# Reordering of the second layer's interleaved work, with a new score-bank layout, softmax normalisation split and per-block V transposes in the windowed attention

A Trainium2 kernel in Tile, reviewed for correctness before it was run.

## The reference

~~~python
import math
import jax
import jax.numpy as jnp
from jax import lax
import numpy as np
D_MODEL = 1024
BATCH = 1
SEQ = 512
DEPTH = 2
DEC_BATCH = 8
DEC_SEQ = 1
PAST_LEN = 1024
PAGE_SIZE = 128
N_A = DEPTH // 2
N_B = DEPTH - N_A
MEM_TOKENS = 256
MEM_HEADS = 4
MEM_W = D_MODEL // 4
MEM_HD = MEM_W // MEM_HEADS
MIX_MAIN = D_MODEL - MEM_W
RET_HEADS = 6
RET_HD = MIX_MAIN // RET_HEADS
RET_CHUNK = 128
SWA_HEADS = 12
SWA_KV_HEADS = 4
SWA_HD = MIX_MAIN // SWA_HEADS
WINDOW = 128
D_FF = 4 * D_MODEL
EPS = 1e-6
kernel_name = 'yoco_retention_swa_sink_memory_decoder'
F32 = jnp.float32
def rmsnorm(x, g):
    xf = x.astype(F32)
    y = xf * lax.rsqrt(jnp.mean(xf * xf, axis=-1, keepdims=True) + EPS)
    return (y * g.astype(F32)).astype(x.dtype)
def sq_relu_mlp(x, g, w_up, w_down):
    h = rmsnorm(x, g) @ w_up
    return jnp.square(jax.nn.relu(h)) @ w_down
def head_groupnorm(o):
    mu = jnp.mean(o, axis=-1, keepdims=True)
    var = jnp.mean(jnp.square(o - mu), axis=-1, keepdims=True)
    return (o - mu) * lax.rsqrt(var + EPS)
def retention_log_decay():
    return jnp.asarray(np.log1p(-(2.0 ** (-5.0 - np.arange(RET_HEADS)))), F32)
def alibi_slopes(n):
    def pow2(m):
        start = 2.0 ** (-8.0 / m)
        return [start ** (i + 1) for i in range(m)]
    if math.log2(n).is_integer():
        s = pow2(n)
    else:
        c = 2 ** int(math.floor(math.log2(n)))
        s = pow2(c) + pow2(2 * c)[0::2][: n - c]
    return np.asarray(s, np.float32)
def retention(q, k, v, s0):
    b, L, h, dk = q.shape
    dv = v.shape[-1]
    c = math.gcd(L, RET_CHUNK)
    n = L // c
    log_g = retention_log_decay()
    qf = q.astype(F32).reshape(b, n, c, h, dk)
    kf = (k.astype(F32) * dk ** -0.5).reshape(b, n, c, h, dk)
    vf = v.astype(F32).reshape(b, n, c, h, dv)
    idx = jnp.arange(c, dtype=F32)
    diff = idx[:, None] - idx[None, :]
    decay = jnp.where(diff >= 0, jnp.exp(jnp.maximum(diff, 0.0)[None] * log_g[:, None, None]), 0.0)
    scores = jnp.einsum('bnqhd,bnkhd->bnhqk', qf, kf) * decay
    inner = jnp.einsum('bnhqk,bnkhe->bnqhe', scores, vf)
    w_k = jnp.exp((c - 1.0 - idx)[:, None] * log_g[None, :])
    kv_chunk = jnp.einsum('bnkhd,bnkhe->bnhde', kf * w_k[:, :, None], vf)
    g_c = jnp.exp(c * log_g)[:, None, None]
    def step(s, kvc):
        return g_c * s + kvc, s
    s_last, s_prev = lax.scan(step, s0.astype(F32), jnp.moveaxis(kv_chunk, 1, 0))
    s_prev = jnp.moveaxis(s_prev, 0, 1)
    w_q = jnp.exp((idx + 1.0)[:, None] * log_g[None, :])
    cross = jnp.einsum('bnqhd,bnhde->bnqhe', qf * w_q[:, :, None], s_prev)
    return (inner + cross).reshape(b, L, h, dv), s_last
def memory_kv(mem, g, w):
    b, m, _ = mem.shape
    k, v = jnp.split(rmsnorm(mem, g) @ w, 2, axis=-1)
    return k.reshape(b, m, MEM_HEADS, MEM_HD), v.reshape(b, m, MEM_HEADS, MEM_HD)
def memory_attention(q, mk, mv):
    s = jnp.einsum('blhd,bmhd->bhlm', q.astype(F32), mk.astype(F32)) * MEM_HD ** -0.5
    p = jax.nn.softmax(s, axis=-1)
    return jnp.einsum('bhlm,bmhd->blhd', p, mv.astype(F32)).astype(q.dtype)
def sink_softmax(s, sink):
    m = jnp.maximum(jnp.max(s, axis=-1, keepdims=True), sink)
    e = jnp.exp(s - m)
    return e / (jnp.sum(e, axis=-1, keepdims=True) + jnp.exp(sink - m))
def windowed_sink_attention(q, k, v, qpos, kpos, sinks):
    g, r, hd = q.shape[3:]
    slopes = jnp.asarray(alibi_slopes(g * r)).reshape(g, r)
    dist = qpos[:, :, None] - kpos[:, None, :]
    valid = (kpos[:, None, :] >= 0) & (dist >= 0) & (dist <= WINDOW)
    s = jnp.einsum('bnqgrd,bnkgd->bngrqk', q.astype(F32), k.astype(F32)) * hd ** -0.5
    s = s - slopes[None, None, :, :, None, None] * dist.astype(F32)[None, :, None, None]
    s = jnp.where(valid[None, :, None, None], s, -jnp.inf)
    sink = sinks.astype(F32).reshape(g, r)[None, None, :, :, None, None]
    p = sink_softmax(s, sink)
    return jnp.einsum('bngrqk,bnkgd->bnqgrd', p, v.astype(F32)).astype(q.dtype)
def window_attention_prompt(q, k, v, sinks):
    b, s_len, hq, hd = q.shape
    hkv = k.shape[2]
    nb = s_len // WINDOW
    qb = q.reshape(b, nb, WINDOW, hkv, hq // hkv, hd)
    kb = k.reshape(b, nb, WINDOW, hkv, hd)
    vb = v.reshape(b, nb, WINDOW, hkv, hd)
    shift = lambda t: jnp.concatenate([jnp.zeros_like(t[:, :1]), t[:, :-1]], axis=1)
    kk = jnp.concatenate([shift(kb), kb], axis=2)
    vv = jnp.concatenate([shift(vb), vb], axis=2)
    start = jnp.arange(nb)[:, None] * WINDOW
    qpos = start + jnp.arange(WINDOW)[None, :]
    kpos = start - WINDOW + jnp.arange(2 * WINDOW)[None, :]
    o = windowed_sink_attention(qb, kk, vv, qpos, kpos, sinks)
    return o.reshape(b, s_len, hq, hd)
def window_attention_decode(q, k_ctx, v_ctx, sinks):
    b, L, hq, hd = q.shape
    hkv = k_ctx.shape[2]
    qpos = (PAST_LEN + jnp.arange(L))[None, :]
    kpos = (PAST_LEN - WINDOW + jnp.arange(WINDOW + L))[None, :]
    o = windowed_sink_attention(q.reshape(b, 1, L, hkv, hq // hkv, hd), k_ctx[:, None], v_ctx[:, None], qpos, kpos, sinks)
    return o.reshape(b, L, hq, hd)
def retention_layer(x, mem_k, mem_v, s0, g_mix, w_in, w_out, g_mlp, w_up, w_down):
    b, L, _ = x.shape
    proj = rmsnorm(x, g_mix) @ w_in
    q, k, v, gate, q_mem = jnp.split(proj, [MIX_MAIN, 2 * MIX_MAIN, 3 * MIX_MAIN, 4 * MIX_MAIN], axis=-1)
    hs = lambda t: t.reshape(b, L, RET_HEADS, RET_HD)
    o_ret, s_new = retention(hs(q), hs(k), hs(v), s0)
    o_ret = (jax.nn.silu(gate.astype(F32)) * head_groupnorm(o_ret).reshape(b, L, MIX_MAIN)).astype(x.dtype)
    o_mem = memory_attention(q_mem.reshape(b, L, MEM_HEADS, MEM_HD), mem_k, mem_v).reshape(b, L, MEM_W)
    x = x + jnp.concatenate([o_ret, o_mem], axis=-1) @ w_out
    return x + sq_relu_mlp(x, g_mlp, w_up, w_down), s_new
def window_layer(x, k_ctx, v_ctx, decode, mem_k, mem_v, sinks, g_mix, w_in, w_out, g_mlp, w_up, w_down):
    b, L, _ = x.shape
    proj = rmsnorm(x, g_mix) @ w_in
    q, q_mem = jnp.split(proj, [MIX_MAIN], axis=-1)
    q = q.reshape(b, L, SWA_HEADS, SWA_HD)
    attn = window_attention_decode if decode else window_attention_prompt
    o_swa = attn(q, k_ctx, v_ctx, sinks).reshape(b, L, MIX_MAIN)
    o_mem = memory_attention(q_mem.reshape(b, L, MEM_HEADS, MEM_HD), mem_k, mem_v).reshape(b, L, MEM_W)
    x = x + jnp.concatenate([o_swa, o_mem], axis=-1) @ w_out
    return x + sq_relu_mlp(x, g_mlp, w_up, w_down)
def trunk(x, mem_k, mem_v, ret_s0, buf_k, buf_v, norm_mix, w_in_a, w_out_a, w_in_b, w_out_b,
          attn_sinks, norm_kv, w_kv, norm_mlp, w_up, w_down, norm_final):
    decode = buf_k is not None
    b, L, _ = x.shape
    ret_states = []
    k_ctx = v_ctx = None
    for l in range(DEPTH):
        if l < N_A:
            x, s = retention_layer(x, mem_k[l], mem_v[l], ret_s0[l], norm_mix[l], w_in_a[l], w_out_a[l],
                                   norm_mlp[l], w_up[l], w_down[l])
            ret_states.append(s)
            continue
        j = l - N_A
        if j == 0:
            k_new, v_new = jnp.split(rmsnorm(x, norm_kv) @ w_kv, 2, axis=-1)
            k_new = k_new.reshape(b, L, SWA_KV_HEADS, SWA_HD)
            v_new = v_new.reshape(b, L, SWA_KV_HEADS, SWA_HD)
            if decode:
                k_ctx = jnp.concatenate([buf_k.astype(x.dtype), k_new], axis=1)
                v_ctx = jnp.concatenate([buf_v.astype(x.dtype), v_new], axis=1)
            else:
                k_ctx, v_ctx = k_new, v_new
        x = window_layer(x, k_ctx, v_ctx, decode, mem_k[l], mem_v[l], attn_sinks[j], norm_mix[l],
                         w_in_b[j], w_out_b[j], norm_mlp[l], w_up[l], w_down[l])
    y = rmsnorm(x, norm_final)
    return y, jnp.stack(ret_states).astype(ret_s0.dtype), k_ctx[:, -WINDOW:], v_ctx[:, -WINDOW:]
def setup_inputs(seed: int = 0) -> dict:
    key = jax.random.key(seed)
    ks = jax.random.split(key, 24)
    nrm = lambda k, shape, s: s * jax.random.normal(k, shape, jnp.float32)
    gain = lambda k, shape: 1.0 + 0.02 * jax.random.normal(k, shape, jnp.float32)
    return {
        'x_prompt': nrm(ks[0], (BATCH, SEQ, D_MODEL), 1.0),
        'x_sample': nrm(ks[1], (DEC_BATCH, DEC_SEQ, D_MODEL), 1.0),
        'cache_mem_k': nrm(ks[2], (DEPTH, DEC_BATCH, MEM_TOKENS, MEM_HEADS, MEM_HD), 1.0),
        'cache_mem_v': nrm(ks[3], (DEPTH, DEC_BATCH, MEM_TOKENS, MEM_HEADS, MEM_HD), 1.0),
        'state_ret': nrm(ks[4], (N_A, DEC_BATCH, RET_HEADS, RET_HD, RET_HD), 0.3),
        'cache_swa_k': nrm(ks[5], (DEC_BATCH, WINDOW, SWA_KV_HEADS, SWA_HD), 1.0),
        'cache_swa_v': nrm(ks[6], (DEC_BATCH, WINDOW, SWA_KV_HEADS, SWA_HD), 1.0),
        'mem_prompt': nrm(ks[7], (BATCH, MEM_TOKENS, D_MODEL), 1.0),
        'norm_mix': gain(ks[8], (DEPTH, D_MODEL)),
        'w_in_a': nrm(ks[9], (N_A, D_MODEL, 4 * MIX_MAIN + MEM_W), D_MODEL ** -0.5),
        'w_out_a': nrm(ks[10], (N_A, MIX_MAIN + MEM_W, D_MODEL), (MIX_MAIN + MEM_W) ** -0.5),
        'w_in_b': nrm(ks[11], (N_B, D_MODEL, MIX_MAIN + MEM_W), D_MODEL ** -0.5),
        'w_out_b': nrm(ks[12], (N_B, MIX_MAIN + MEM_W, D_MODEL), (MIX_MAIN + MEM_W) ** -0.5),
        'attn_sinks': nrm(ks[13], (N_B, SWA_HEADS), 1.0),
        'norm_mem': gain(ks[14], (DEPTH, D_MODEL)),
        'w_mem_kv': nrm(ks[15], (DEPTH, D_MODEL, 2 * MEM_W), D_MODEL ** -0.5),
        'norm_kv': gain(ks[16], (D_MODEL,)),
        'w_kv': nrm(ks[17], (D_MODEL, 2 * SWA_KV_HEADS * SWA_HD), D_MODEL ** -0.5),
        'norm_mlp': gain(ks[18], (DEPTH, D_MODEL)),
        'w_up': nrm(ks[19], (DEPTH, D_MODEL, D_FF), D_MODEL ** -0.5),
        'w_down': nrm(ks[20], (DEPTH, D_FF, D_MODEL), D_FF ** -0.5),
        'norm_final': gain(ks[21], (D_MODEL,)),
    }
def reference(x_prompt, x_sample, cache_mem_k, cache_mem_v, state_ret, cache_swa_k, cache_swa_v, mem_prompt,
              norm_mix, w_in_a, w_out_a, w_in_b, w_out_b, attn_sinks, norm_mem, w_mem_kv, norm_kv, w_kv,
              norm_mlp, w_up, w_down, norm_final):
    mem_pairs = [memory_kv(mem_prompt, norm_mem[l], w_mem_kv[l]) for l in range(DEPTH)]
    mem_k_prompt = jnp.stack([p[0] for p in mem_pairs])
    mem_v_prompt = jnp.stack([p[1] for p in mem_pairs])
    ret0 = jnp.zeros((N_A, x_prompt.shape[0], RET_HEADS, RET_HD, RET_HD), state_ret.dtype)
    y_prompt, ret_prompt, swa_k_prompt, swa_v_prompt = trunk(
        x_prompt, mem_k_prompt, mem_v_prompt, ret0, None, None,
        norm_mix, w_in_a, w_out_a, w_in_b, w_out_b, attn_sinks, norm_kv, w_kv, norm_mlp, w_up, w_down, norm_final)
    y_sample, ret_sample, swa_k_sample, swa_v_sample = trunk(
        x_sample, cache_mem_k, cache_mem_v, state_ret, cache_swa_k, cache_swa_v,
        norm_mix, w_in_a, w_out_a, w_in_b, w_out_b, attn_sinks, norm_kv, w_kv, norm_mlp, w_up, w_down, norm_final)
    return (y_prompt, y_sample, ret_prompt, ret_sample, swa_k_prompt, swa_v_prompt, swa_k_sample, swa_v_sample,
            mem_k_prompt.astype(cache_mem_k.dtype), mem_v_prompt.astype(cache_mem_v.dtype))
_drawn_inputs = setup_inputs
def setup_inputs(seed=0):
    import zlib
    import numpy as np
    out = dict(_drawn_inputs(seed))
    spreads = {}
    factors = {'attn_sinks': 2.854, 'norm_mem': 2.773, 'norm_kv': 7.772, 'norm_final': 7.513}
    for name, (base, spread) in spreads.items():
        noise = np.random.default_rng([zlib.crc32(name.encode()), seed]).standard_normal(out[name].shape)
        drawn = base * np.exp(spread * noise) if base else spread * noise
        out[name] = jnp.asarray(drawn.astype(out[name].dtype))
    for name, factor in factors.items():
        out[name] = (out[name] * factor).astype(out[name].dtype)
    return out
~~~

## The kernel before

This version passed the check below.

Parts that the change does not touch are left out, as marked.

~~~python
import itertools
import math
from contextlib import ExitStack, contextmanager
from functools import partial
import numpy as np
import concourse.bacc as bacc
import concourse.bass as bass
import concourse.tile as tile
from concourse import mybir
from concourse.bass_utils import run_bass_kernel_spmd
F32 = mybir.dt.float32
F32R = mybir.dt.float32r
I32 = mybir.dt.int32
AF = mybir.ActivationFunctionType
ALU = mybir.AluOpType
AX = mybir.AxisListType
P = 128
D = 1024
KT = D // P
T = 512
NB = 8
TT = T + NB
HALVES = (slice(0, T // 2), slice(T // 2, TT))
EVEN = TT // 2
MEM = 256
RH = 6
NCH = T // P
SH = 12
FFG = 4
FK = 8
UK = KT // 2
EPS = 1e-6
NEG = -1e30
DK = P ** -0.5
SCALE = 64 ** -0.5
RS = -8192.0
ROLE_7 = ('mm', 'mm', 'ws')
BUFS_F = dict(blk=2, u=5, t=5, ws=2)
ROLE_D = ('wt', 'ot')
ORDER_F = "uddudduddudd"
ENG_UL = "vvvvvvvv"
ENG_T = "vvvp"
ENG_L = "vvpppvp"
ENG_R = dict(a='ppppvppv', m='pppppppv', f='pppppppv', b='vvvvvpvv', y='vppppppv')
ENG_B = "pvvvvvvv"
ENG_W = "pvppppvp"
BUFS_W = dict(wr=3, wh=3, wl=3)
BUFS_A = dict(blk=2, qkv=6, wp=2, mp=4, wpT=3, qw=1, kvs=1, ld=5)
BANKS = dict(mm=3, ws=2, wt=2, ot=1)
ORDER_A = "mhhhmhhhshkkhshkhshshkkkakhaakghhaghhhggghg"
ROLE_W = "mm"
BUFS_B = dict(blk=2, wp=3, mp=4, wpT=6, ld=5)
TAIL_P = (3, 5, 7)
STORES = ((1, 3, 5, 7), (0, 2, 4, 7))
KEEP = 4
POOL_W = (1, 4, 5)
POOL_N = (0, 1)
ORDER_B = "kasakkskasqqsaqwqwqwwqWwWWwWooSSSoSowWWowoWWoo"
def alibi_slopes(n):
    def pow2(m):
        start = 2.0 ** (-8.0 / m)
        return [start ** (i + 1) for i in range(m)]
    if math.log2(n).is_integer():
        s = pow2(n)
    else:
        c = 2 ** int(math.floor(math.log2(n)))
        s = pow2(c) + pow2(2 * c)[0::2][: n - c]
    return np.asarray(s, np.float32)
SLOPES = alibi_slopes(SH)
LOG_G = np.log1p(-(2.0 ** (-5.0 - np.arange(RH)))).astype(np.float32)
G1 = [float(x) for x in np.exp(LOG_G)]
GC = [float(x) for x in np.exp(np.float32(P) * LOG_G)]
def head_of(blk, half):
    return 6 * (blk // 3) + 3 * half + blk % 3
GAINS = ("mix0", "mix1", "mem0", "mem1", "kv", "mlp0", "mlp1", "final")
def constants():
    idx = np.arange(P, dtype=np.float32)
    diff = idx[None, :] - idx[:, None]
    dec = np.where(diff >= 0, np.exp(np.maximum(diff, 0)[None] * LOG_G[:, None, None]), 0.0)
    wq = np.exp((idx + 1.0)[None, :] * LOG_G[:, None])
    dist = idx[:, None] + P - np.arange(2 * P, dtype=np.float32)[None, :]
    sb = np.zeros((P, P + 1), np.float32)
    msk = np.zeros((P, 2, P), np.float32)
    for j in range(4):
        for h in range(SH):
            sb[32 * j + h] = -SLOPES[h] * (P - np.arange(P + 1, dtype=np.float32))
    for b in range(NB):
        msk[b, b // 4, 32 * (b % 4):32 * (b % 4) + 32] = 1.0
    groups = {
        "c": {"ident": np.eye(P), "ones": np.ones((P, 1))},
        "ca": {"decay": (dec * DK).transpose(1, 0, 2), "wq": np.broadcast_to(wq[None], (P, RH, P)),
               "wk": np.exp((P - 1.0 - idx)[:, None] * LOG_G[None, :]) * DK},
# ... lines 93 to 95 left out
CONSTS = constants()
def build(tc, d, o):
    nc = tc.nc
    with ExitStack() as ctx:
        pool = lambda name, bufs, **kw: ctx.enter_context(tc.tile_pool(name=name, bufs=bufs, **kw))
# ... lines 101 to 109 left out
        def phase(name, **tags):
            with tc.tile_pool(name=name, bufs=1) as w:
                now["w"], now["tags"] = w, tags
                yield
        def ps(name, role):
            return pp.tile([P, 512], F32, name=name, tag=role, bufs=banks[role])
        def half(name, dt=F32, shape=None):
            return hp.tile(shape or [P, 4, TT], dt, name=name, tag="half")
        def blk(name, shape=None, tag="blk", dt=F32):
            return now["w"].tile(shape or [P, TT], dt, name=name, tag=tag, bufs=now["tags"][tag])
        def ld(name, shape):
            return blk(name, shape, "ld")
        def engine(choice, i, turn=0):
            return nc.gpsimd if choice[len(choice) // 2 * (turn % 2) + i] == "p" else nc.vector
        def small(name, shape, tag=None):
            return sp.tile(shape, F32, name=name, tag=tag or name)
        f = lambda ap: ap.bitcast(F32)
        v2 = lambda ap: ap.rearrange("p (a b) -> p a b", a=2)
        class Pair:
            def __init__(self, name):
                self.name, self.t = name, {}
            def _at(self, part, kt):
# ... lines 132 to 134 left out
                return self.t[k][:, kt % 4, :]
            def hi(self, kt, sl=slice(0, TT), rows=slice(0, P)):
                return self._at("h", kt)[rows, sl]
            def lo(self, kt, sl=slice(0, TT), rows=slice(0, P)):
                return self._at("l", kt)[rows, sl]
            def put(self, kt, src, sl=slice(0, TT), rows=slice(0, P), eng=nc.vector):
                nc.scalar.copy(out=self.hi(kt, sl, rows), in_=src)
                eng.tensor_sub(out=self.lo(kt, sl, rows), in0=src, in1=f(self.hi(kt, sl, rows)))
        gains = cp.tile([P, len(GAINS), KT], F32, name="gains")
        sinks = cp.tile([P, SH + 1], F32, name="sinks")
        xs = cp.tile([P, KT, TT], F32, name="xs")
        x = [xs[:, kt, :] for kt in range(KT)]
        nc.sync.dma_start(out=gains, in_=d["gains"])
        def const(group, get):
# ... lines 149 to 155 left out
            return out
        ident, ones = const("c", cp.tile)
        def gain(name, kt):
            return gains[:, GAINS.index(name), kt:kt + 1]
        def chunk(src, n, name, place=None, eng=nc.vector, by=None):
            raw = wp.tile([P, n], F32, name=f"{name}r", tag="wr", bufs=BUFS_W["wr"])
            wh, wl = place or (wp.tile([P, n], F32R, name=f"{name}{i}", tag=f"w{i}", bufs=BUFS_W[f"w{i}"]) for i in "hl")
            def fill(s=slice(0, n)):
                nc.sync.dma_start(out=raw[:, s], in_=src[:, s])
                if by:
                    w = raw.rearrange("p (k c) -> p k c", k=KT)
                    nc.gpsimd.tensor_tensor(out=w, in0=w, in1=gains[:, GAINS.index(by), :].unsqueeze(2).to_broadcast([P, KT, n // KT]),
                                            op=ALU.mult)
                nc.scalar.copy(out=wh[:, s], in_=raw[:, s])
                eng.tensor_sub(out=wl[:, s], in0=raw[:, s], in1=f(wh[:, s]))
            return (wh, wl), fill
        def weights(*args, **kw):
            w, fill = chunk(*args, **kw)
            fill()
            return w
        def part(name, s, role="mm"):
            return ps(f"{name}{s}", role)[:, :HALVES[s].stop - HALVES[s].start]
        def product(t, w, act, b, s, order, nb, k):
            wh, wl = w
# ... lines 180 to 233 left out
        def seven(src, op, u, name, turn):
            n = UK * P
            raw = [wp.tile([P, KT * P], F32, name=f"{name}r{i}", tag="wr", bufs=BUFS_W["wr"]) for i in range(2)]
# ... lines 237 to 240 left out
            def parts(ids, t):
                h, l = (wp.tile([P, KT * P], F32R, name=f"{name}{i}{ids[0]}", tag=f"w{i}", bufs=BUFS_W[f"w{i}"]) for i in "hl")
# ... lines 243 to 292 left out
        class Rms:
# ... lines 294 to 304 left out
            def finish(self, before=None):
# ... lines 306 to 319 left out
                r = rp.tile([P, n], F32, name=f"{name}r", tag="rms")
# ... lines 321 to 329 left out
        def rms(name, tag="blk"):
# ... lines 331 to 333 left out
            return m
        def evac(out, ts, t, r, scale=1.0):
            nc.vector.scalar_tensor_tensor(out=out[:, ts], in0=t, scalar=scale, in1=r[:, ts], op0=ALU.mult, op1=ALU.mult)
        def normed(m, jobs):
# ... lines 338 to 354 left out
        def mem_rms():
# ... lines 356 to 359 left out
            memx["rt"] = now["w"].tile([P, 2], F32, name="mem_rt")
            memx["r"] = now["w"].tile([P, MEM], F32, name="mem_r")
            nc.vector.tensor_scalar(out=memx["rt"], in0=rt, scalar1=1.0 / RS, scalar2=None, op0=ALU.mult)
            nc.vector.tensor_copy(out=memx["r"], in_=r)
        def mem_kv(l):
# ... lines 365 to 374 left out
            kT = keep.tile([P, 2, MEM], F32, name=f"memk{l}")
            v = keep.tile([P, 2, MEM], F32, name=f"memv{l}")
# ... lines 377 to 400 left out
        def side_by_side(*pairs):
            last = None
            for pair in pairs:
                for m in reversed(pair):
                    i = m()
                    if last is not None:
                        tc.add_manual_dep(i.ins, last.ins.name, mybir.DependencyInfo(
                            mybir.DependencyClass.NoSync, mybir.DependencyReason.DATA), reason="side by side")
                    last = i
        def mem_attention(l, qm, out):
            kT, v = memkv[l]
            rows = [slice(0, 64), slice(64, P)]
            for bl in range(2):
# ... lines 414 to 430 left out
                for mh in range(2):
# ... lines 432 to 438 left out
                    side_by_side([partial(nc.tensor.matmul, pv[r, :], v[:, mh, (2 * bl + hh) * 64:(2 * bl + hh) * 64 + 64], pT[hh],
                                          start=mh == 0, stop=mh == 1) for hh, r in enumerate(rows)])
                out.put(6 + bl, pv, slice(0, T))
                yield
        def mem_sample(l, qm, out):
            qdm = now["w"].tile([P, 2, NB, 32], F32, name="qdm")
            nc.gpsimd.memset(qdm, 0.0)
            for bl in range(2):
                for hh in range(2):
                    r = slice(64 * hh, 64 * hh + 64)
                    nc.vector.tensor_copy(out=qdm[r, bl, :, 2 * bl + hh], in_=qm[bl][r, T:TT])
            for g in range(2):
                s = ps(f"ss{l}{g}", "ws")[:, 0:MEM]
                for j in range(4):
                    kc = ld(f"kc{l}{g}{j}", [P, 2, MEM])
# ... lines 454 to 457 left out
                p = blk(f"sp{l}{g}", [P, MEM], "wp")
                nm, sm, ri = (small(n, [P, 1]) for n in ("snm", "ssm", "sri"))
                nc.vector.tensor_reduce(out=nm, in_=s, axis=AX.X, op=ALU.max, negate=True)
                nc.scalar.activation(out=p, in_=s, func=AF.Exp, bias=nm, accum_out=sm)
                nc.vector.reciprocal(out=ri, in_=sm)
                nc.vector.tensor_scalar(out=p, in0=p, scalar1=ri, scalar2=None, op0=ALU.mult)
                yield
                t = ps(f"st{l}{g}", "wt")[:, 0:MEM]
                for mh in range(2):
                    nc.tensor.transpose(t[:, mh * P:mh * P + P], p[:, mh * P:mh * P + P], ident)
                pT = blk(f"spT{l}{g}", [P, 2, P], "wpT")
                nc.vector.tensor_copy(out=pT.rearrange("p a b -> p (a b)"), in_=t)
                ov = ps(f"sv{l}{g}", "ot")[:, 0:MEM]
                for j in range(4):
                    vc = ld(f"vc{l}{g}{j}", [P, 2, MEM])
# ... lines 473 to 476 left out
                osb = blk(f"so{l}{g}", [P, MEM], "wp")
                nc.scalar.copy(out=osb, in_=ov)
                tv = ps(f"sx{l}{g}", "wt")[:, 0:MEM].rearrange("p (l j c) -> p l j c", l=2, j=4)
                for bl in range(2):
                    nc.tensor.transpose(tv[:, bl], osb[:, bl * P:bl * P + P], ident)
                res = small("mres", [P, 2, 4])
                for bl in range(2):
# ... lines 484 to 489 left out
        def retention(h, q, k, v, out):
            fl = lambda a: a.rearrange("p a b -> p (a b)")
            tok = [blk(f"{s}tok{h}", [P, NCH, P], "wp") for s in "kv"]
            for i, src in enumerate((k, v)):
                t = ps(f"rt{h}{i}", "wt")
                for n in range(NCH):
                    nc.tensor.transpose(t[:, n * P:n * P + P], src[:, n * P:n * P + P], ident)
                if i == 0:
                    nc.scalar.mul(out=fl(tok[0]), in_=t, mul=ca["wk"][:, h:h + 1])
                else:
                    nc.scalar.copy(out=fl(tok[1]), in_=t)
            ktok, vtok = tok
            qw = blk(f"qw{h}", [P, NCH - 1, P], "qw")
            nc.gpsimd.tensor_mul(out=qw, in0=q[:, P:T].rearrange("p (n q) -> p n q", q=P),
                                 in1=ca["wq"][:, h:h + 1, :].to_broadcast([P, NCH - 1, P]))
            t = ps(f"rs{h}", "ws")
            for n in range(NCH):
                cs = slice(n * P, n * P + P)
                nc.tensor.matmul(t[:, cs], k[:, cs], q[:, cs], start=True, stop=True)
            st = blk(f"sc{h}", [P, NCH, P], "wpT")
            nc.vector.tensor_mul(out=st, in0=t.rearrange("p (n q) -> p n q", n=NCH),
                                 in1=ca["decay"][:, h:h + 1, :].to_broadcast([P, NCH, P]))
            t = ps(f"rk{h}", "ws")
            for n in range(NCH):
                nc.tensor.matmul(t[:, n * P:n * P + P], ktok[:, n, :], vtok[:, n, :], start=True, stop=True)
            S = blk(f"S{h}", [P, NCH, P], "wpT")
            nc.vector.tensor_copy(out=S[:, 0, :], in_=t[:, 0:P])
            for n in range(1, NCH):
                nc.vector.scalar_tensor_tensor(out=S[:, n, :], in0=S[:, n - 1, :], scalar=GC[h],
                                               in1=t[:, n * P:n * P + P], op0=ALU.mult, op1=ALU.add)
            nc.gpsimd.dma_start(out=o["ret_p"][:, h, :], in_=S[:, NCH - 1, :])
            s0 = []
            ks = small("ks", [P, NB])
            nc.vector.tensor_scalar(out=ks, in0=k[:, T:TT], scalar1=DK, scalar2=None, op0=ALU.mult)
            for g in range(2):
                t = ps(f"rb{h}{g}", "wt").rearrange("p (b e) -> p b e", e=P)
                gs = slice(4 * g, 4 * g + 4)
                s0.append(ld(f"s0{h}{g}", [P, 4, P]))
                nc.sync.dma_start(out=s0[g], in_=d["S0"][:, h, gs])
                for j in range(4):
                    b = T + 4 * g + j
                    nc.tensor.transpose(t[:, j, :], v[:, b:b + 1].to_broadcast([P, P]), ident)
                kv = blk(f"kvs{h}{g}", [P, 4, P], "kvs")
                nc.vector.tensor_tensor(out=kv, in0=t, in1=ks[:, gs].unsqueeze(2).to_broadcast([P, 4, P]), op=ALU.mult)
                nc.vector.scalar_tensor_tensor(out=s0[g], in0=s0[g], scalar=G1[h], in1=kv, op0=ALU.mult, op1=ALU.add)
                nc.gpsimd.dma_start(out=o["ret_s"][:, h, gs], in_=s0[g])
            NG = NCH + 2
            to, ts = ps(f"ro{h}", "ot"), ps(f"rp{h}", "ws")
            for n in range(NCH):
                nc.tensor.matmul(to[:, n * P:n * P + P], st[:, n, :], vtok[:, n, :], start=True, stop=n == 0)
                if n:
                    nc.tensor.matmul(to[:, n * P:n * P + P], qw[:, n - 1, :], S[:, n - 1, :], start=False, stop=True)
            for b in range(NB):
                j, g = b % 4, b // 4
                nc.tensor.matmul(ts[32 * j:32 * j + 32, g * P:g * P + P], q[:, T + b:T + b + 1].to_broadcast([P, 32]),
                                 s0[g][:, j, :], start=True, stop=True, tile_position=(0, 32 * j))
            sl = lambda n: to[:, n * P:n * P + P] if n < NCH else ts[:, (n - NCH) * P:(n - NCH) * P + P]
            bs = small("bs", [P, NG, 6])
            mv = small("mv", [P, NG, 2])
            for n in range(NG):
                nc.vector.bn_stats(out=bs[:, n, :], in_=sl(n))
                nc.vector.bn_aggr(out=mv[:, n, :], in_=bs[:, n, :])
            a, y = (small(f"gn{i}", [P, NG]) for i in "ay")
            nc.vector.tensor_scalar(out=a, in0=mv[:, :, 1], scalar1=EPS, scalar2=None, op0=ALU.add)
            rsqrt(y, a)
            nc.vector.tensor_scalar(out=y, in0=y, scalar1=1.0 / RS, scalar2=None, op0=ALU.mult)
            on = blk(f"on{h}", [P, NCH, P], "wp"), blk(f"op{h}", [P, 2, P], "kvs")
            for n in range(NG):
                nc.vector.tensor_scalar(out=on[n // NCH][:, n % NCH, :], in0=sl(n), scalar1=mv[:, n, 0:1], scalar2=y[:, n:n + 1],
                                        op0=ALU.subtract, op1=ALU.mult)
            tx, ty = ps(f"rx{h}", "wt"), ps(f"ry{h}", "wt")
            for n in range(NG):
                nc.tensor.transpose((tx if n < NCH else ty)[:, (n % NCH) * P:(n % NCH) * P + P], on[n // NCH][:, n % NCH, :], ident)
            nc.scalar.copy(out=out[:, 0:T], in_=tx)
            nc.vector.tensor_copy(out=out[:, T:TT].rearrange("p (g j) -> p g j", g=2),
                                  in_=ty[:, 0:2 * P].rearrange("p (g j c) -> p g j c", g=2, j=4)[:, :, :, 0])
        def win_pair(kb, q, kT, vt, out, role):
            rows = [slice(0, 64), slice(64, P)]
            for qb in range(NCH):
                qs = slice(qb * P, qb * P + P)
                k0 = 0 if qb else P
                ks = slice((qb - 1) * P + k0, qb * P + P)
                kbs = range(k0 // P, 2)
                ot = ps(f"wo{kb}{qb}", "ot")
                s = [[ps(f"ws{kb}{qb}{hh}{i}", role if i else "ws").rearrange("p (b m) -> p b m", b=2) for i in range(2)]
                     for hh in range(2)]
                sv = [[s[hh][i // 2][:, i % 2, k0:] for i in range(3)] for hh in range(2)]
                side_by_side(*([partial(nc.tensor.matmul, sv[hh][i], q[3 * kb + i][r, qs], kT[r, ks], start=True, stop=True)
                                for hh, r in enumerate(rows)] for i in range(3)))
                p = blk(f"wp{kb}{qb}", [P, 6, 2 * P], "wp")
                pv = p[:, :, k0:]
                for j in range(6):
                    nc.vector.scalar_tensor_tensor(out=pv[:, j, :], in0=cb["nd"][:, k0:], scalar=float(SLOPES[6 * kb + j]),
                                                   in1=sv[j // 3][j % 3], op0=ALU.mult, op1=ALU.add)
                m, nm, sm, es = (small(f"w{i}", [P, 6]) for i in ("m", "nm", "sm", "es"))
                sk = sinks[:, 6 * kb:6 * kb + 6]
                nc.vector.tensor_reduce(out=m, in_=pv, axis=AX.X, op=ALU.max)
                nc.vector.tensor_max(out=m, in0=m, in1=sk)
                nc.vector.tensor_scalar(out=nm, in0=m, scalar1=-1.0, scalar2=None, op0=ALU.mult)
                nc.vector.tensor_sub(out=es, in0=sk, in1=m)
                nc.scalar.activation(out=es, in_=es, func=AF.Exp)
                for j in range(6):
                    nc.scalar.activation(out=pv[:, j, :], in_=pv[:, j, :], func=AF.Exp, bias=nm[:, j:j + 1],
                                         accum_out=sm[:, j:j + 1])
                nc.vector.tensor_add(out=sm, in0=sm, in1=es)
                nc.vector.reciprocal(out=sm, in_=sm)
                for j in range(6):
                    (nc.gpsimd if j % 3 in POOL_N else nc.vector).tensor_scalar(
                        out=pv[:, j, :], in0=pv[:, j, :], scalar1=sm[:, j:j + 1], scalar2=1.0, op0=ALU.mult, op1=ALU.mult)
                yield
                for kk in kbs:
                    pT = []
                    for hh in range(2):
                        t = ps(f"wt{kb}{qb}{hh}{kk}", "wt")
                        for i in range(3):
                            nc.tensor.transpose(t[:, i * P:i * P + P], p[:, 3 * hh + i, kk * P:kk * P + P], ident)
                        pT.append(blk(f"wpT{kb}{qb}{hh}{kk}", [P, 3 * P], "wpT"))
                        nc.scalar.copy(out=pT[hh], in_=t[:, 0:3 * P])
                    side_by_side([partial(nc.tensor.matmul, ot[r, 0:3 * P], vt[:, qb - 1 + kk, (2 * kb + hh) * 64:(2 * kb + hh) * 64 + 64],
                                          pT[hh], start=kk == k0 // P, stop=kk == 1) for hh, r in enumerate(rows)])
                for i in range(3):
                    out.put(3 * kb + i, ot[:, i * P:i * P + P], qs)
                yield
        def win_sample(q, kT, vs, out):
            for i in range(6):
                for hh in range(2):
                    r = slice(64 * hh, 64 * hh + 64)
                    nc.vector.tensor_copy(out=cb["qdw"][r, i // 3, :, head_of(i, hh)], in_=q[i][r, T:TT])
            tn = ps("wsn", "wt")[0:NB, 0:MEM]
            for i in range(2):
                nc.tensor.transpose(tn[:, i * P:i * P + P], vs[:, i, :], ident)
            vn = small("wvn", [NB, MEM])
            nc.vector.tensor_copy(out=vn, in_=tn)
            nc.gpsimd.dma_start(out=o["swa_vs"][P - 1], in_=vn)
            for g in range(2):
                s = ps(f"wss{g}", "ws")[:, 0:P + 1]
                for j2 in range(2):
                    b0 = 4 * g + 2 * j2
                    kc = ld(f"kwc{g}{j2}", [P, 2, 2, P + 1])
                    nc.sync.dma_start(out=kc[:, :, :, 0:P], in_=d["swa_k"][:, :, b0:b0 + 2])
                    for kb in range(2):
                        nc.vector.tensor_copy(out=kc[:, kb, :, P], in_=kT[kb][:, T + b0:T + b0 + 2])
                    nc.gpsimd.dma_start(out=o["swa_ks"][:, :, b0:b0 + 2], in_=kc[:, :, :, 1:P + 1])
                    for j in range(2 * j2, 2 * j2 + 2):
                        for kb in range(2):
                            nc.tensor.matmul(s[32 * j:32 * j + 32, :], cb["qdw"][:, kb, 4 * g + j, :], kc[:, kb, j % 2, :],
                                             start=kb == 0, stop=kb == 1, tile_position=(0, 32 * j))
                p = blk(f"wsp{g}", [P, P + 1], "wp")
                nc.vector.tensor_add(out=p, in0=s, in1=cb["sbias"])
                m, nm, sm, es = (small(f"ws{i}", [P, 1]) for i in ("m", "nm", "sm", "es"))
                sk = sinks[:, SH:SH + 1]
                nc.vector.tensor_reduce(out=m, in_=p, axis=AX.X, op=ALU.max)
                nc.vector.tensor_max(out=m, in0=m, in1=sk)
                nc.vector.tensor_scalar(out=nm, in0=m, scalar1=-1.0, scalar2=None, op0=ALU.mult)
                nc.scalar.activation(out=es, in_=nm, func=AF.Exp, bias=sk)
                nc.scalar.activation(out=p, in_=p, func=AF.Exp, bias=nm, accum_out=sm)
                nc.vector.tensor_add(out=sm, in0=sm, in1=es)
                nc.vector.reciprocal(out=sm, in_=sm)
                nc.vector.tensor_scalar(out=p, in0=p, scalar1=sm, scalar2=None, op0=ALU.mult)
                yield
                t = ps(f"wst{g}", "wt")
                nc.tensor.transpose(t[:, 0:P], p[:, 0:P], ident)
                nc.tensor.transpose(t[0:NB, P:2 * P], p[:, P:P + 1].to_broadcast([P, NB]), ident)
                pT = blk(f"wspT{g}", [P, P], "wpT")
                nc.scalar.copy(out=pT, in_=t[:, 0:P])
                pn = small("wpn", [NB, P])
                nc.vector.tensor_mul(out=pn, in0=t[0:NB, P:2 * P], in1=cb["msk"][0:NB, g, :])
                ov = ps(f"wso{g}", "ot")[:, 0:MEM]
                nc.tensor.matmul(ov, pn, vn, start=True, stop=False, skip_group_check=True)
                for j in range(4):
                    if j % 2 == 0:
                        b0 = 4 * g + j
                        vc = ld(f"vwc{b0}", [P, 2, MEM])
                        nc.sync.dma_start(out=vc, in_=d["swa_v"][:, b0:b0 + 2])
                        nc.gpsimd.dma_start(out=o["swa_vs"][0:P - 1, b0:b0 + 2], in_=vc[1:P])
                    nc.tensor.matmul(ov[32 * j:32 * j + 32, :], pT[:, 32 * j:32 * j + 32], vc[:, j % 2, :],
                                     start=False, stop=j == 3, tile_position=(0, 32 * j), skip_group_check=True)
                osb = blk(f"wsosb{g}", [P, MEM], "wp")
                nc.scalar.copy(out=osb, in_=ov)
                tv = ps(f"wsx{g}", "wt")[:, 0:MEM].rearrange("p (l j c) -> p l j c", l=2, j=4)
                for kb in range(2):
                    nc.tensor.transpose(tv[:, kb], osb[:, kb * P:kb * P + P], ident)
                res = small("wres", [P, 6, 4])
                for i in range(6):
# ... lines 674 to 679 left out
        def mlp(l, last):
# ... lines 681 to 684 left out
            def up(g, hid):
                for n in range(0, FK, 2):
# ... lines 687 to 690 left out
                    for i in range(2):
                        nc.vector.scalar_tensor_tensor(out=u[i], in0=u[i], scalar=0.0, in1=r[0], op0=ALU.max, op1=ALU.mult)
                        nc.scalar.square(out=u[i], in_=u[i])
                        hid.put(n + i, u[i])
# ... lines 695 to 703 left out
            def down_last(g, hid):
# ... lines 705 to 709 left out
                for s, ts in enumerate(HALVES):
                    n = ts.stop - ts.start
                    m = Rms(n, n // 4, f"y{s}", "t", s == 1)
                    for mb in range(KT):
# ... lines 714 to 716 left out
                        m.add(mb, x[mb][:, ts])
                        nc.scalar.mul(out=x[mb][:, ts], in_=x[mb][:, ts], mul=gain("final", mb))
                        next(norm, None)
                    norm = final(m, s, ts)
                for _ in norm:
                    pass
            high = now["w"].tile([P, 4, 4, TT], F32R, name=f"hid{l}")
# ... lines 724 to 731 left out
            for g in range(1, FFG):
                run(ORDER_F, u=up(g, hids[g]), d=down(g - 1, hids[g - 1]))
            if last:
                down_last(FFG - 1, hids[FFG - 1])
            else:
                for _ in down(FFG - 1, hids[FFG - 1]):
                    pass
        def run(order, **work):
            for w in order:
                next(work[w], None)
# ... lines 742 to 744 left out
        def layer_a():
            idle = blk("idle", [P, 512], "qkv").bitcast(mybir.dt.bfloat16)[:, 0:512]
            nc.vector.memset(idle, 0.0)
            t = ps("idle", "ot")
            for _ in range(10):
                nc.tensor.matmul(t, idle[:, 0:P], idle, start=True, stop=True)
# ... lines 751 to 756 left out
            chunks = [chunk(d["w_in_a"][i], D, f"qm{i}") for i in range(2)]
            acc = {(i, s): part(f"qm{i}", s, "ws" if i and s else "mm") for i in range(2) for s in range(2)}
            for kt in range(KT):
                if kt % 2 == 0:
# ... lines 761 to 764 left out
                for (i, s), t in acc.items():
                    product(t, chunks[i][0], a, 0, s, [kt], 1, range(KT))
            m = Rms(TT, TT // 5, "a", "qkv")
            for kt in range(KT):
                m.add(kt, x[kt])
            for (i, s), t in acc.items():
                nc.scalar.copy(out=qm[i][:, HALVES[s]], in_=t)
            r = normed(m, [(q, SCALE) for q in qm])
            decay, wq, ca["wk"] = const("ca", now["w"].tile)
# ... lines 774 to 776 left out
            def heads():
                for h in range(RH):
                    qkv = [blk(f"{s}{h}", tag="qkv") for s in "qkv"]
                    for i in range(3):
                        for _, ts, t in project(d["w_in_a"][2 + 3 * h + i], a, f"qkv{h}{i}"):
                            evac(qkv[i], ts, t, r)
                        if i < 2:
                            yield
                    retention(h, *qkv, oret[h])
                    yield
            def gate(h):
                gt = blk(f"gt{h}")
                for _, ts, t in project(d["w_in_a"][20 + h], a, f"ga{h}"):
                    evac(gt, ts, t, r, 0.5)
                th = blk(f"th{h}")
                nc.scalar.activation(out=th, in_=gt, func=AF.Tanh)
                nc.vector.scalar_tensor_tensor(out=gt, in0=th, scalar=1.0, in1=gt, op0=ALU.add, op1=ALU.mult)
                nc.vector.tensor_mul(out=gt, in0=gt, in1=oret[h])
                out.put(h, gt)
            def memory():
                mem_load()
                yield
                mem_rms()
                yield
            run(ORDER_A, h=heads(), g=(gate(h) for h in range(RH)), m=memory(), k=(step for l in range(2) for step in mem_kv(l)),
                s=mem_sample(0, qm, out), a=mem_attention(0, qm, out))
            for mb in range(KT):
                for _, ts, t in project(d["w_out_a"][mb], out, f"oa{mb}", [6, 7, 0, 1, 2, 3, 4, 5]):
                    residual(mb, ts, t)
        def layer_b():
            b = Pair("b")
            for kt in range(KT):
                b.put(kt, x[kt], eng=engine(ENG_B, kt))
            m = rms("b", "wp")
            r = None
            sb = now["w"].tile
            cb["qdw"] = sb([P, 2, NB, 32], F32, name="qdw")
            nc.gpsimd.memset(cb["qdw"], 0.0)
            cb["nd"], cb["sbias"], msk = const("cb", sb)
            cb["msk"] = msk.rearrange("p (g q) -> p g q", g=2)
            qb_ = [half(f"qb{i}") for i in range(2)]
            q = [qb_[i // 4][:, i % 4, :] for i in range(8)]
            qm = q[6:8]
            kvb = half("kvb", shape=[P, 4 * TT])
            kT = [kvb[:, i * TT:(i + 1) * TT] for i in range(2)]
            vt = kvb[:, 2 * TT:2 * TT + NCH * MEM].rearrange("p (n e) -> p n e", n=NCH)
            vT = [blk(f"vT{i}") for i in range(2)]
            vs = small("vs", [P, 2, NB])
            out = Pair("ob")
            def project_kv(i):
                for _, ts, t in project(d["w_kv"][i], b, f"kv{i}", by="kv"):
                    evac((kT + vT)[i], ts, t, r)
                if i == 1:
                    nc.gpsimd.dma_start(out=o["swa_kp"],
                                        in_=kvb[:, 0:2 * TT].rearrange("p (i t) -> p i t", i=2)[:, :, T - P:T])
                if i == 3:
                    for n in range(2):
                        t = ps(f"vtokp{n}", "wt")
                        for m in range(2):
                            for i in range(2):
                                nc.tensor.transpose(t[:, m * MEM + i * P:m * MEM + i * P + P],
                                                    vT[i][:, (2 * n + m) * P:(2 * n + m + 1) * P], ident)
                        nc.scalar.copy(out=vt[:, 2 * n:2 * n + 2, :].rearrange("p b e -> p (b e)"), in_=t)
                    nc.gpsimd.dma_start(out=o["swa_vp"], in_=vt[:, NCH - 1, :])
                    for i in range(2):
                        nc.vector.tensor_copy(out=vs[:, i, :], in_=vT[i][:, T:TT])
            def project_q(i):
                for _, ts, t in project(d["w_in_b"][i], b, f"qb{i}", by="mix1"):
                    evac(q[i], ts, t, r, SCALE)
            r = first(m, [(d["w_in_b"][6 + i], b, f"qb{6 + i}", qm[i]) for i in range(2)], SCALE, "mix1")
            src = lambda mb: (d["w_out_b"][mb], KT * P, f"ob{mb}")
            order = [6, 7, 0, 1, 2, 3, 4, 5]
            ahead = []
            def project_out(mb, s):
                if s == 0:
                    t = half(f"obw{mb}", F32R, [P, 2, KT * P]) if mb < KEEP else None
                    ahead.append(weights(*src(mb), t if t is None else [t[:, 0], t[:, 1]], nc.gpsimd if mb in POOL_W else nc.vector))
                t = part(f"ob{mb}", s)
                product(t, ahead[mb], out, 0, s, order, 1, order)
                residual(mb, HALVES[s], t)
            run(ORDER_B, k=(project_kv(i) for i in range(4)), q=(project_q(i) for i in range(6)),
                w=win_pair(0, q, kT[0], vt, out, ROLE_W), W=win_pair(1, q, kT[1], vt, out, ROLE_W),
                s=mem_sample(1, qm, out), S=win_sample(q, kT, vs, out), a=mem_attention(1, qm, out),
                o=(project_out(mb, 0) for mb in range(KEEP + 3)))
            for mb in range(KEEP + 3):
                project_out(mb, 1)
            for mb in range(KEEP + 3, KT):
                for _, ts, t in project(d["w_out_b"][mb], out, f"ob{mb}", order):
                    residual(mb, ts, t)
        def final(m, s, ts):
            r = m.finish()[1]
            for kt in range(KT):
                y = x[kt][:, ts]
                (nc.vector if s and kt not in TAIL_P else nc.gpsimd).tensor_mul(out=y, in0=y, in1=r)
                if kt in STORES[s]:
                    k = slice(max((i for i in STORES[s] if i < kt), default=-1) + 1, kt + 1)
                    nc.sync.dma_start(out=o["yT"][:, k, ts], in_=xs[:, k, ts])
                yield
        with phase("A", **BUFS_A):
            layer_a()
        with phase("FA", **BUFS_F):
            mlp(0, False)
        with phase("B", **BUFS_B):
            layer_b()
        with phase("FB", **BUFS_F):
            mlp(1, True)
OUTS = {
    "yT": (P, KT, TT), "ret_p": (P, RH, P), "ret_s": (P, RH, NB, P), "swa_kp": (P, 2, P), "swa_vp": (P, MEM),
    "swa_ks": (P, 2, NB, P), "swa_vs": (P, NB, MEM), "mem_k": (2, P, 2, MEM), "mem_v": (2, P, 2, MEM),
}
def _fm(a):
    return a.T.reshape(-1, P, a.shape[0]).transpose(1, 0, 2)
def _tiles(w, n=P):
    k, m = w.shape
    return w.reshape(k // P, P, m // n, n).transpose(2, 1, 0, 3).reshape(m // n, P, -1)
def kernel(**inputs):
# ... lines 893 to 925 left out
    for n, a in arrays.items():
        feed[f"in_{n}"] = np.ascontiguousarray(a)
        d[n] = nc.dram_tensor(f"in_{n}", a.shape, F32, kind="ExternalInput").ap()
    for n, s in OUTS.items():
        o[n] = nc.dram_tensor(f"out_{n}", s, F32, kind="ExternalOutput").ap()
# ... lines 931 to 933 left out
    z = {n: np.asarray(res[f"out_{n}"]) for n in OUTS}
    y = z["yT"].transpose(2, 1, 0).reshape(TT, D)
    return (
        np.ascontiguousarray(y[:T]).reshape(1, T, D),
# ... lines 938 to 948 left out
~~~

## The change

The change lets windowed attention start earlier and takes load off the Pool engine. K and V blocks are projected in the order 0, 2, 1, 3, and each V block is transposed as soon as it exists, so the first head group can run before the second group's K and V are ready. The six score tiles of a query block are packed into three PSUM banks instead of four, and the row-tiled matmul pairs rotate over them. Normalisation moves from Pool to Vector and Scalar, and `ORDER_B` is retuned to interleave the pieces.

~~~diff
--- before.py
+++ after.py
@@ -53,10 +53,10 @@
 TAIL_P = (3, 5, 7)
 STORES = ((1, 3, 5, 7), (0, 2, 4, 7))
 KEEP = 4
 POOL_W = (1, 4, 5)
-POOL_N = (0, 1)
-ORDER_B = "kasakkskasqqsaqwqwqwwqWwWWwWooSSSoSowWWowoWWoo"
+ACT_N = (2, 5)
+ORDER_B = "kaksqaqsqwakwswkwaqwswqwWqWSwWoSWoSWoSWoWoWooW"
 def alibi_slopes(n):
     def pow2(m):
         start = 2.0 ** (-8.0 / m)
         return [start ** (i + 1) for i in range(m)]
@@ -570,11 +570,10 @@
                 k0 = 0 if qb else P
                 ks = slice((qb - 1) * P + k0, qb * P + P)
                 kbs = range(k0 // P, 2)
                 ot = ps(f"wo{kb}{qb}", "ot")
-                s = [[ps(f"ws{kb}{qb}{hh}{i}", role if i else "ws").rearrange("p (b m) -> p b m", b=2) for i in range(2)]
-                     for hh in range(2)]
-                sv = [[s[hh][i // 2][:, i % 2, k0:] for i in range(3)] for hh in range(2)]
+                s = [ps(f"ws{kb}{qb}{i}", role if i == 2 else "ws").rearrange("p (b m) -> p b m", b=2) for i in range(3)]
+                sv = [[s[i][:, n, k0:] for i, n in at] for at in (((1, 0), (0, 1), (2, 1)), ((0, 0), (2, 0), (1, 1)))]
                 side_by_side(*([partial(nc.tensor.matmul, sv[hh][i], q[3 * kb + i][r, qs], kT[r, ks], start=True, stop=True)
                                 for hh, r in enumerate(rows)] for i in range(3)))
                 p = blk(f"wp{kb}{qb}", [P, 6, 2 * P], "wp")
                 pv = p[:, :, k0:]
@@ -593,10 +592,12 @@
                                          accum_out=sm[:, j:j + 1])
                 nc.vector.tensor_add(out=sm, in0=sm, in1=es)
                 nc.vector.reciprocal(out=sm, in_=sm)
                 for j in range(6):
-                    (nc.gpsimd if j % 3 in POOL_N else nc.vector).tensor_scalar(
-                        out=pv[:, j, :], in0=pv[:, j, :], scalar1=sm[:, j:j + 1], scalar2=1.0, op0=ALU.mult, op1=ALU.mult)
+                    if j in ACT_N:
+                        nc.scalar.mul(out=pv[:, j, :], in_=pv[:, j, :], mul=sm[:, j:j + 1])
+                    else:
+                        nc.vector.tensor_scalar(out=pv[:, j, :], in0=pv[:, j, :], scalar1=sm[:, j:j + 1], scalar2=None, op0=ALU.mult)
                 yield
                 for kk in kbs:
                     pT = []
                     for hh in range(2):
@@ -823,24 +824,23 @@
             vT = [blk(f"vT{i}") for i in range(2)]
             vs = small("vs", [P, 2, NB])
             out = Pair("ob")
             def project_kv(i):
+                dst = kT[i] if i < 2 else vT[i - 2]
                 for _, ts, t in project(d["w_kv"][i], b, f"kv{i}", by="kv"):
-                    evac((kT + vT)[i], ts, t, r)
+                    evac(dst, ts, t, r)
                 if i == 1:
                     nc.gpsimd.dma_start(out=o["swa_kp"],
                                         in_=kvb[:, 0:2 * TT].rearrange("p (i t) -> p i t", i=2)[:, :, T - P:T])
+                if i > 1:
+                    t = ps(f"vtokp{i}", "wt")
+                    for n in range(NCH):
+                        nc.tensor.transpose(t[:, n * P:n * P + P], dst[:, n * P:n * P + P], ident)
+                    e = (i - 2) * P
+                    nc.scalar.copy(out=vt[:, :, e:e + P], in_=t.rearrange("p (n e) -> p n e", n=NCH))
+                    nc.vector.tensor_copy(out=vs[:, i - 2, :], in_=dst[:, T:TT])
                 if i == 3:
-                    for n in range(2):
-                        t = ps(f"vtokp{n}", "wt")
-                        for m in range(2):
-                            for i in range(2):
-                                nc.tensor.transpose(t[:, m * MEM + i * P:m * MEM + i * P + P],
-                                                    vT[i][:, (2 * n + m) * P:(2 * n + m + 1) * P], ident)
-                        nc.scalar.copy(out=vt[:, 2 * n:2 * n + 2, :].rearrange("p b e -> p (b e)"), in_=t)
                     nc.gpsimd.dma_start(out=o["swa_vp"], in_=vt[:, NCH - 1, :])
-                    for i in range(2):
-                        nc.vector.tensor_copy(out=vs[:, i, :], in_=vT[i][:, T:TT])
             def project_q(i):
                 for _, ts, t in project(d["w_in_b"][i], b, f"qb{i}", by="mix1"):
                     evac(q[i], ts, t, r, SCALE)
             r = first(m, [(d["w_in_b"][6 + i], b, f"qb{6 + i}", qm[i]) for i in range(2)], SCALE, "mix1")
@@ -853,9 +853,9 @@
                     ahead.append(weights(*src(mb), t if t is None else [t[:, 0], t[:, 1]], nc.gpsimd if mb in POOL_W else nc.vector))
                 t = part(f"ob{mb}", s)
                 product(t, ahead[mb], out, 0, s, order, 1, order)
                 residual(mb, HALVES[s], t)
-            run(ORDER_B, k=(project_kv(i) for i in range(4)), q=(project_q(i) for i in range(6)),
+            run(ORDER_B, k=(project_kv(i) for i in (0, 2, 1, 3)), q=(project_q(i) for i in range(6)),
                 w=win_pair(0, q, kT[0], vt, out, ROLE_W), W=win_pair(1, q, kT[1], vt, out, ROLE_W),
                 s=mem_sample(1, qm, out), S=win_sample(q, kT, vs, out), a=mem_attention(1, qm, out),
                 o=(project_out(mb, 0) for mb in range(KEEP + 3)))
             for mb in range(KEEP + 3):
~~~

## The check

The check is the build for the chip, then a run in the instruction-level simulator with its race detector on. The run must end, and the outputs must be finite and agree with the reference within bounds. The ways it can end:

A. it passes
B. a data race: two accesses to the same memory (SBUF, PSUM or DRAM) that nothing orders, a PSUM bank conflict among them
C. a semaphore race: a wait that different increments can meet, or an increment or clear that is not ordered with a wait and can change what the wait sees
D. deadlock or hang: instructions wait on each other for ever, whether the build finds the cycle, the simulator stops, or the run times out
E. NaN or inf turns up in an output or on the way
F. wrong values: finite, but they differ from the reference by more than the check allows
G. a read of memory that was never written or still holds another tile's data, or an access out of bounds
H. the build refuses the kernel: no space, an operand or instruction that the hardware rules do not allow, or a check of the builder such as low-precision accumulation
I. the chip stops the program with an error

## The review, before the run

**Order string (least trusted).** `run` calls `next(work[w], None)` once per letter, so `ORDER_B` is the program order. Dependency tracking orders accesses as the code issues them. A read issued before its write becomes a write-after-read pair and does not wait for the data.

The new string splits as `kaks qaqs qwak wswk waqw swqw WqWS wWoS WoSW oSWo WoWo oW`.

- k: 4 steps, at 1, 3, 12, 16, giving blocks 0, 2, 1, 3.
- q: 6 steps, at 5, 7, 9, 19, 23, 26.
- w: 8 steps, first at 10.
- W: 9 letters, at 25, 27, 30, 33, and so on. The generator has 8 steps, so the last is a no-op.
- o: 7 steps, first at 31.

`win_pair` has no yield before its scores, so its first step issues the matmuls on `q[3 * kb + i][r, qs]`.

- Pair 0 needs q0 to q2, which are finished at 9, before w at 10. This is safe.
- Pair 1 needs q3, q4 and q5. Its first step is at 25, but only five q letters precede it. `project_q(5)` runs at 26.
- So at 25, `q[5][r, 0:128]` is the operand of two score matmuls, and nothing has written it.

`q[5]` is `qb_[1][:, 1, :]`. That tile already has its slot through `qm` and q4, so the read resolves to a real address. Its bytes are either left from an earlier "half" tile of previous phases or never written. The simulator refuses a read of either. The old string had all six q before its first W.

There is a second violation. `project_out(0, 0)` at 31 multiplies `out` over `HALVES[0]`, tokens 0 to 255, for all eight blocks. Blocks 3 to 5, tokens 128 to 255, are put by pair 1's fourth step. Only three W precede 31 and the fourth is at 33. The old string had exactly four W before its first o.

**K and V dependencies.** Pair 0 reads `kT[0]` and `vt[..., 0:128]`, written at 1 and 3. Pair 1 reads `kT[1]` (12) and `vt[..., 128:256]` (16). Safe. The `swa_kp` store at i == 1 follows block 0, and the `swa_vp` store at i == 3 follows block 2. `win_sample` starts at 28, after both `vs` halves and all q.

**V transposes.** Four 128-column transposes fill one 512-column bank. `t.rearrange("p (n e) -> p n e", n=NCH)` lands in `vt[:, :, e:e + P]`, the same layout as before.

**Score banks.** Issue order, with `reversed(pair)`, is banks 0, 1, 2, 0, 1, 2. The two row halves of a pair never share a bank, and reuse is three matmuls apart. The Trainium skill's PSUM page warns of different row tiles in one bank and quadrant; this rotation avoids issuing such writes back to back. Each matmul is start and stop in its own columns, so clearing the bank's written-bits loses no partial sum. All six (bank, column) slots are distinct. Two "ws" slots and one of three "mm" slots suffice.

**SBUF slots.** "wp" has 3 buffers. At 21 the live ones are `sp11`, `wp02` and `so11`; at 32 they are `wsp0`, `wp11` and `wsosb0`. Three fit. `vT` keeps its two "blk" slots in the same first-write order. No slot cycle was found.

**Normalisation.** `nc.scalar.mul` with a [P, 1] operand appears elsewhere in the kernel, and `scalar2=None` does too. `ACT_N` j = 2, 5 covers the remaining heads without overlap. Numerics are unchanged.

**Semaphores.** None is written by hand.

The early read at letter 25 comes first. It would show as wrong values or NaN only if the uninitialised-read guard missed it.

Chances: A 3%, B 2%, C 0.5%, D 1.5%, E 3%, F 4%, G 85%, H 0.5%, I 0.5%.

Forecast: G.

## The result

The version failed with a data race.

~~~text
PsumBankConflict: PSUM bank conflict (core 0): PE WRITE(ws000_8435) and the earlier PE WRITE(ws000_8435) both use PSUM bank 4, partitions 0-31, and nothing orders them: the earlier instruction is PE instruction #5513 and engine PE is only synchronized with PE instructions through #5470. PSUM collision: two Tensor Engine matmuls from different row tiles (stationary operands at SBUF partitions 64 and 0, tiling mode 64x128) write the same PSUM bank quadrant (partitions 0-127 and 0-127) without ordering. The PE array runs different row tiles of one tiling mode concurrently; on trn2 this is NRT error 1004 (PSUM_COLLISION) at 4 or more fp32 columns per matmul and silently wrong sums at 1-2 columns. Order the two with a semaphore wait, or put them on different banks. (neuron-cc's scheduler fences such pairs, in a pass concourse does not run; Tile serializes the accesses to each PSUM bank.)
Prior Instruction I-8438 :  PE Matmult out=[dt.float32@ws000_8435_set+128:[[512, 128], [1, 128]]] in=[dt.float32@kvb_7819_set+133120:[[2080, 64], [1, 128]], dt.float32@qb0_7817_set+133120:[[2080, 64], [1, 128]]] start_tensor_calc=True stop_tensor_calc=True tile_size=(64, 128) tile_position=(64, 0) 
Current Instruction I-8441 :  PE Matmult out=[dt.float32@ws000_8435_set+384:[[512, 128], [1, 128]]] in=[dt.float32@kvb_7819_set:[[2080, 64], [1, 128]], dt.float32@qb0_7817_set+520:[[2080, 64], [1, 128]]] start_tensor_calc=True stop_tensor_calc=True tile_size=(64, 128) tile_position=(0, 0)  update:S[PE_49]+=4
~~~

## The repair

A later version passed the same check. Against the failing version:

~~~diff
--- before.py
+++ after.py
@@ -49,19 +49,19 @@
 BANKS = dict(mm=3, ws=2, wt=2, ot=1)
 ORDER_A = "mhhhmhhhshkkhshkhshshkkkakhaakghhaghhhggghg"
 ROLE_W = "mm"
 BUFS_B = dict(blk=2, wp=3, mp=4, wpT=6, ld=5)
 TAIL_P = (3, 5, 7)
 STORES = ((1, 3, 5, 7), (0, 2, 4, 7))
 KEEP = 4
 POOL_W = (1, 4, 5)
 ACT_N = (2, 5)
-ORDER_B = "kaksqaqsqwakwswkwaqwswqwWqWSwWoSWoSWoSWoWoWooW"
+ORDER_B = "kaksqaqsqwakwswkwaqwswqwqWwWSWSWoWoSWoSWoWooo"
 def alibi_slopes(n):
     def pow2(m):
         start = 2.0 ** (-8.0 / m)
         return [start ** (i + 1) for i in range(m)]
     if math.log2(n).is_integer():
         s = pow2(n)
     else:
         c = 2 ** int(math.floor(math.log2(n)))
         s = pow2(c) + pow2(2 * c)[0::2][: n - c]
@@ -565,20 +565,21 @@
                                   in_=ty[:, 0:2 * P].rearrange("p (g j c) -> p g j c", g=2, j=4)[:, :, :, 0])
         def win_pair(kb, q, kT, vt, out, role):
             rows = [slice(0, 64), slice(64, P)]
             for qb in range(NCH):
                 qs = slice(qb * P, qb * P + P)
                 k0 = 0 if qb else P
                 ks = slice((qb - 1) * P + k0, qb * P + P)
                 kbs = range(k0 // P, 2)
                 ot = ps(f"wo{kb}{qb}", "ot")
-                s = [ps(f"ws{kb}{qb}{i}", role if i == 2 else "ws").rearrange("p (b m) -> p b m", b=2) for i in range(3)]
-                sv = [[s[i][:, n, k0:] for i, n in at] for at in (((1, 0), (0, 1), (2, 1)), ((0, 0), (2, 0), (1, 1)))]
+                s = [[ps(f"ws{kb}{qb}{hh}{i}", role if i else "ws").rearrange("p (b m) -> p b m", b=2) for i in range(2)]
+                     for hh in range(2)]
+                sv = [[s[hh][i // 2][:, i % 2, k0:] for i in range(3)] for hh in range(2)]
                 side_by_side(*([partial(nc.tensor.matmul, sv[hh][i], q[3 * kb + i][r, qs], kT[r, ks], start=True, stop=True)
                                 for hh, r in enumerate(rows)] for i in range(3)))
                 p = blk(f"wp{kb}{qb}", [P, 6, 2 * P], "wp")
                 pv = p[:, :, k0:]
                 for j in range(6):
                     nc.vector.scalar_tensor_tensor(out=pv[:, j, :], in0=cb["nd"][:, k0:], scalar=float(SLOPES[6 * kb + j]),
                                                    in1=sv[j // 3][j % 3], op0=ALU.mult, op1=ALU.add)
                 m, nm, sm, es = (small(f"w{i}", [P, 6]) for i in ("m", "nm", "sm", "es"))
                 sk = sinks[:, 6 * kb:6 * kb + 6]
~~~

## Which parts matter

Each of these was run through the same check:

- only the part of the repair at lines 58 to 58 (from `ORDER_B = "kaksqaqsqwakwswkwaqwswqwWqWSwWoSWoSWoSWoWoWooW"`) of the failing version: failed with a data race, as before
- only the part of the repair at lines 574 to 575 (from `s = [ps(f"ws{kb}{qb}{i}", role if i == 2 else "ws").rearrange("p (b m)`) of the failing version: read memory that it had not written, or went out of bounds ("RuntimeError: Attempt to read data for sbuf tensor qb1_7818 (id: 792) accessed memory that's potentially conflicting with /   - f07_3689 (line 117, ")

## Why

**The fault.** The first error comes from the new score-bank layout. It is two lines: `s = [ps(f"ws{kb}{qb}{i}", role if i == 2 else "ws")...` makes three tiles for six score matmuls, and the `at` table in `sv` places them.

For `hh=0`, at i = 0, 1, 2, the table gives (1,0), (0,1), (2,1). For `hh=1` it gives (0,0), (2,0), (1,1). `side_by_side` takes each pair with `reversed`, so the issue order is:

1. hh=1, i=0: tile 0, column block 0
2. hh=0, i=0: tile 1, block 0
3. hh=1, i=1: tile 2, block 0
4. hh=0, i=1: tile 0, block 1
5. hh=1, i=2: tile 1, block 1
6. hh=0, i=2: tile 2, block 1

Every one of the three banks receives one matmul from `rows[0]` and one from `rows[1]`. Those halves start at SBUF partitions 0 and 64, so they are different row tiles of the array. Both outputs cover all 128 partitions.

The message is matmuls 1 and 4 of the trip kb=0, qb=0, where `k0` is 128. The earlier one writes `ws000` at +128. Its operands sit at 133120 = 64 × 2080, which is partition 64, with query block 0. That is hh=1, i=0. The later one writes +384 = 256 + 128. Its query operand is at +520 = `TT`, which is block 1 on partition 0. That is hh=0, i=1.

In the printed code only `side_by_side` links them, and its edges are `NoSync`: they fix issue order and emit no wait. The tool confirms this: PE instruction #5513 is the earlier write, and PE had synchronised only through #5470. Two matmuls in between are not a wait.

**A second fault behind it.** In the failing `ORDER_B`, the first `W` is letter 25 and the sixth `q` is letter 26. Pair 1's first scores therefore read `q[5]`, a block of `qb1`, before it is written. The run with only the bank repair stops on a read of `qb1_7818` that still conflicts with an older tile, `f07_3689`. The race lies earlier in program order: the first `w`, which issues the scores of kb=0, is letter 10.

By count, the first `o` (letter 31) also precedes the fourth `W` (letter 33). Blocks 3 to 5 of `out` would then lack tokens 128 to 255 in that product. No run shows this on its own.

**The repair.** Lines 574 to 575 remove the race. They restore the older layout with two tiles of its own for each `hh` (`s[hh][i // 2]`), so four banks are used and none receives two row tiles within a trip. That is a cure: the conflicting pair no longer shares a bank. The order repair alone leaves the race as before, so it plays no part in it.

The new `ORDER_B` cures the early read. All six `q` now come by letter 25, ahead of the first `W` at 26. Four `W` (26, 28, 30, 32) come ahead of the first `o` at 33. Both parts are needed to pass.

The normalisation split (`ACT_N`), the per-block V transposes and the (0, 2, 1, 3) projection order remain in the passing version and are not involved.

**Not settled.** The tool text says that Tile serialises accesses to each PSUM bank, yet no such wait covered these two. Why is not shown. An ordered three-bank version, with a wait between the row halves, is not run.

## On a chip

It could do harm: the Trainium skill's PSUM page says that two row tiles of one tiling mode writing the same bank and quadrant raise error 1004 at 4 or more fp32 columns per matmul, and these matmuls write 128. Whether writes three matmuls apart really overlap in time on a chip is shown by nothing here.

## The review in hindsight

The review listed the right bank sequence, "banks 0, 1, 2, 0, 1, 2", and named the right rule. It then closed the point with "this rotation avoids issuing such writes back to back" and gave B 2%. It assumed that distance in issue order counts as ordering.

It checked that "The two row halves of a pair never share a bank" and that reuse is three matmuls apart. The first and fourth matmuls belong to different pairs and different halves, and both go to the review's bank 0, which the message calls PSUM bank 4. The `NoSync` edges in `side_by_side` add no wait between them. The old `s[hh][...]` indexing, which kept the halves in separate banks, was the other clue.

The read of `q[5]` before `project_q(5)` was a real fault. The run with only the bank repair stopped on a read of that block's tile. But it comes at letter 25, while the racing scores of pair 0 start at letter 10, so in program order the race comes before it.

## What to carry to other kernels

When a change packs row-tiled matmuls into fewer PSUM banks, list for each bank the start partitions of the operands that write it. Two different row tiles of one tiling mode in one bank and quadrant need a wait or an explicit drain between them, or separate banks or quadrants; spacing them out or adding a `NoSync` edge does not order them. When an interleaving string is retuned, count each producer letter against the first consumer letter that reads what it writes. After finding one fault, check whether earlier code fails before it.
